# A change to a kernel

A Trainium2 kernel in Tile. Each change is traced through the code before it is run; then its result is given, and at the end why.

## The inputs

From the reference program:

~~~python
D_MODEL = 1024
BATCH = 1
SEQ = 1024
DEPTH = 1
CHUNK = 64
HEAD_DIM = 64
MIX_WIDTH = D_MODEL
A_HEADS = (MIX_WIDTH // 2) // HEAD_DIM
A_KV_HEADS = 2
A_GROUP = A_HEADS // A_KV_HEADS
A_WINDOW = 128
A_BAND_CHUNKS = -(-A_WINDOW // CHUNK) + 1
B_HEADS = (MIX_WIDTH - A_HEADS * HEAD_DIM) // HEAD_DIM
B_LEFT_CHUNKS = 8
B_BAND_CHUNKS = B_LEFT_CHUNKS + 1
B_MAX_REL = 128
D_FF = 4 * D_MODEL
EPS = 1e-6
NEG_INF = -1e30
QA_W = A_HEADS * HEAD_DIM
KA_W = A_KV_HEADS * HEAD_DIM
QB_W = B_HEADS * HEAD_DIM
PROJ_W = QA_W + 2 * KA_W + 3 * QB_W
kernel_name = "hybrid_swa_sink_chunk_relpos_block"
_drawn_inputs = setup_inputs
def setup_inputs(seed: int = 0) -> dict:
    key = jax.random.key(seed)
    ks = jax.random.split(key, 13)
    f32 = jnp.float32
    def nrm(k, shape, scale):
        return jax.random.normal(k, shape, f32) * scale
    return {
        "x": nrm(ks[0], (BATCH, SEQ, D_MODEL), 1.0),
        "norm1_g": 1.0 + nrm(ks[1], (DEPTH, D_MODEL), 0.02),
        "w_in": nrm(ks[2], (DEPTH, D_MODEL, PROJ_W), D_MODEL ** -0.5),
        "sinks_a": nrm(ks[3], (DEPTH, A_HEADS), 0.5),
        "rel_bias_b": nrm(ks[4], (DEPTH, B_HEADS, 2 * B_MAX_REL + 1), 0.1),
        "out_norm_a_g": 1.0 + nrm(ks[5], (DEPTH, QA_W), 0.02),
        "out_norm_b_g": 1.0 + nrm(ks[6], (DEPTH, QB_W), 0.02),
        "w_out": nrm(ks[7], (DEPTH, MIX_WIDTH, D_MODEL), MIX_WIDTH ** -0.5),
        "norm2_g": 1.0 + nrm(ks[8], (DEPTH, D_MODEL), 0.02),
        "w_ff1": nrm(ks[9], (DEPTH, D_MODEL, D_FF), D_MODEL ** -0.5),
        "w_ff2": nrm(ks[10], (DEPTH, D_FF, D_MODEL), D_FF ** -0.5),
        "final_norm_g": 1.0 + nrm(ks[11], (D_MODEL,), 0.02),
    }
def setup_inputs(seed=0):
    import zlib
    import numpy as np
    out = dict(_drawn_inputs(seed))
    spreads = {}
    factors = {'out_norm_a_g': 5.267, 'out_norm_b_g': 5.081, 'norm2_g': 3.961, 'final_norm_g': 2.823}
    for name, (base, spread) in spreads.items():
        noise = np.random.default_rng([zlib.crc32(name.encode()), seed]).standard_normal(out[name].shape)
        drawn = base * np.exp(spread * noise) if base else spread * noise
        out[name] = __import__('jax').numpy.asarray(drawn.astype(out[name].dtype))
    for name, factor in factors.items():
        out[name] = (out[name] * factor).astype(out[name].dtype)
    return out
~~~

## The kernel

This version passes the check below.

~~~python
from contextlib import ExitStack
import concourse.bass as bass
import concourse.tile as tile
from concourse import mybir
from concourse._compat import with_exitstack
from concourse.masks import make_identity
F32 = mybir.dt.float32
F32R = mybir.dt.float32r
AF = mybir.ActivationFunctionType
ALU = mybir.AluOpType
PSUM = bass.MemoryType.PSUM
DRAM = bass.MemoryType.DRAM
P = 128
SEQ = 1024
D = 1024
NK = D // P
TB = SEQ // P
HALF = 512
DFF = 4096
NF = DFF // P
HD = 64
EPS = 1e-6
NEG = -1e30
BIG = 3e38
QA0, KA0, VA0, QB0, KB0, VB0 = 0, 512, 640, 768, 1280, 1792
NPAGES = 35
FG = 2
LOOK_AHEAD = 2
A_FILL = 6
B_FILL = (8, 16)
POOL_NORM = ((1, 0), (1, 1))
@with_exitstack
def kernel_body(
    ctx: ExitStack,
    tc: tile.TileContext,
    x: bass.AP,
    xT: bass.AP,
    norm1_g: bass.AP,
    w_in: bass.AP,
    sinks: bass.AP,
    relb: bass.AP,
    dist: bass.AP,
    og: bass.AP,
    w_out: bass.AP,
    norm2_g: bass.AP,
    w_ff1: bass.AP,
    w_ff2: bass.AP,
    final_g: bass.AP,
    out: bass.AP,
):
    nc = tc.nc
    cp = ctx.enter_context(tc.tile_pool(name="cp", bufs=1))
    main = ctx.enter_context(tc.tile_pool(name="main", bufs=1))
    small = ctx.enter_context(tc.tile_pool(name="small", bufs=4))
    dp = ctx.enter_context(tc.tile_pool(name="dp", bufs=1, space=DRAM))
    def f(ap):
        return ap.bitcast(F32)
    def page(shape, name, dt=F32R):
        return main.tile(shape, dt, tag="pg", bufs=NPAGES, name=name)
    def stage(shape, name):
        return main.tile(shape, F32, tag="ws", bufs=3, name=name)
    ident = cp.tile([P, P], F32, name="ident")
    make_identity(nc, ident)
    ones = cp.tile([P, 1], F32, name="ones")
    nc.vector.memset(ones, 1.0)
    eps4 = cp.tile([P, 1], F32, name="eps4")
    nc.vector.memset(eps4, EPS / 4)
    nsink = cp.tile([P, 8], F32, name="nsink")
    psink = cp.tile([P, 8], F32, name="psink")
    ogc = cp.tile([P, 8], F32, name="ogc")
    g1c = cp.tile([P, 8], F32, name="g1c")
    nc.scalar.dma_start(g1c, norm1_g)
    warm = cp.tile([P, 1], F32, name="warm")
    nc.scalar.activation(warm, eps4, AF.Sqrt)
    pe_order = {"on": False, "last": None}
    def pe(ins):
        if pe_order["on"]:
            if pe_order["last"] is not None:
                dep = mybir.DependencyInfo(mybir.DependencyClass.NoSync, mybir.DependencyReason.DATA)
                tc.add_manual_dep(ins.ins, pe_order["last"], dep, reason="program order")
            pe_order["last"] = ins.ins.name
    def matmul(*args, **kw):
        pe(nc.tensor.matmul(*args, **kw))
    def transpose(*args):
        pe(nc.tensor.transpose(*args))
    def split_l(engine, lo, full, hi):
        engine.tensor_tensor(lo, full, f(hi), ALU.subtract)
    def rstd(ss, n, width, name, r=None):
        if r is None:
            r = small.tile([P, width], F32, tag=f"rs{width}", name=f"r_{name}")
        u = small.tile([P, width], F32, tag=f"ru{width}", name=f"u_{name}")
        w = small.tile([P, width], F32, tag=f"rw{width}", name=f"w_{name}")
        q = small.tile([P, width], F32, tag=f"rq{width}", name=f"q_{name}")
        nc.scalar.activation(u, ss, AF.Sqrt, bias=eps4, scale=1.0 / (4 * n))
        nc.vector.tensor_scalar(w, ss, 1.0 / (4 * n), EPS / 4, ALU.mult, ALU.add)
        nc.vector.reciprocal(q, u)
        nc.vector.tensor_tensor(w, w, q, ALU.mult)
        nc.vector.tensor_tensor(w, w, u, ALU.add)
        nc.vector.reciprocal(r, w)
        return r
    def mm3(ps, a, b, start, stop):
        matmul(ps, a[0], b[0], start=start, stop=False)
        matmul(ps, a[0], b[1], start=False, stop=False)
        matmul(ps, a[1], b[0], start=False, stop=stop)
    def load_weight(src, shape, name, low_engine, parts=1, between=()):
        st = stage(shape, f"st_{name}")
        w = [page(shape, f"w{hl}_{name}") for hl in range(2)]
        n = shape[1] // parts
        for i in range(parts):
            c = slice(i * n, (i + 1) * n)
            nc.sync.dma_start(st[:, c], src[:, c])
            nc.scalar.activation(w[0][:, c], st[:, c], AF.Copy)
            split_l(low_engine, w[1][:, c], st[:, c], w[0][:, c])
            if i < len(between):
                between[i]()
        return w
    yd = dp.tile([8, P, SEQ], F32, name="yd")
    ap_ = ExitStack()
    sp_ = ExitStack()
    sp = sp_.enter_context(tc.tile_pool(name="sp", bufs=1))
    sps = sp_.enter_context(tc.tile_pool(name="sps", bufs=1, space=PSUM))
    r1 = cp.tile([P, TB], F32, name="r1")
    R1 = page([P, SEQ], "R1", F32)
    xT_src = xT.rearrange("(k p) s -> p k s", p=P)
    nT = [[[page([P, 2, HALF], f"nT{t}{hl}{g}") for g in range(4)] for hl in range(2)] for t in range(2)]
    def load_xT(t, g):
        xs = sp.tile([P, 2, HALF], F32, tag="xs", bufs=6, name=f"xs{t}{g}")
        for k in range(2):
            nc.sync.dma_start(xs[:, k], xT_src[:, 2 * g + k, t * HALF : (t + 1) * HALF])
        for k in range(2):
            gain = g1c[:, 2 * g + k : 2 * g + k + 1]
            hi = nT[t][0][g][:, k]
            nc.scalar.activation(hi, xs[:, k], AF.Copy, scale=gain)
            nc.vector.scalar_tensor_tensor(nT[t][1][g][:, k], xs[:, k], gain, f(hi), ALU.mult, ALU.subtract)
    def token_scales(t):
        ss = small.tile([P, 4], F32, tag="ss4", name=f"ss1_{t}")
        for b in range(4):
            tb = 4 * t + b
            xs = sp.tile([P, D], F32, tag="xr", bufs=4, name=f"xr{tb}")
            nc.sync.dma_start(xs, x[tb * P : (tb + 1) * P, :])
            nc.scalar.activation(xs, xs, AF.Square, accum_out=ss[:, b : b + 1])
        c = slice(4 * t, 4 * t + 4)
        rstd(ss, D, 4, f"n1_{t}", r1[:, c])
        tp = sps.tile([P, HALF], F32, tag="r", bufs=2, name=f"r1_{t}")
        for b in range(4):
            transpose(tp[:, b * P : (b + 1) * P], r1[:, 4 * t + b : 4 * t + b + 1].to_broadcast([P, P]), ident)
        nc.scalar.activation(R1[:, t * HALF : (t + 1) * HALF], tp, AF.Copy)
    def project(acc, w, t, ks=range(NK)):
        for k in ks:
            n = [nT[t][hl][k // 2][:, k % 2, :] for hl in range(2)]
            mm3(acc, (w[0][:, k], w[1][:, k]), n, k == 0, k == NK - 1)
    def place(acc, kind, name, dst, t, psum, tag, bufs):
        st = main.tile([P, 2, HALF], F32R, tag="tst", bufs=2, name=f"ts_{name}_{t}")
        c = slice(t * HALF, (t + 1) * HALF)
        if kind == "v":
            nc.vector.tensor_tensor(f(st[:, 0]), acc, R1[:, c], ALU.mult)
            tp = psum.tile([P, 4, 2, HD], F32, tag=tag, bufs=bufs, name=f"vt_{name}_{t}")
            for b in range(4):
                transpose(tp[:, b].rearrange("p a c -> p (a c)"), f(st[:, 0, b * P : (b + 1) * P]), ident)
            hi = dst[t][:, :, :, :HD]
            nc.scalar.activation(hi, tp, AF.Copy)
            split_l(nc.vector, dst[t][:, :, :, HD:], tp, hi)
            return
        if kind[0] == "q":
            nc.vector.scalar_tensor_tensor(f(st[:, 1]), acc, HD**-0.5, R1[:, c], ALU.mult, ALU.mult)
        else:
            nc.vector.tensor_tensor(f(st[:, 1]), acc, R1[:, c], ALU.mult)
        nc.scalar.activation(st[:, 0], f(st[:, 1]), AF.Copy)
        if kind[0] == "q":
            split_l(nc.gpsimd, st[:, 1], f(st[:, 1]), st[:, 0])
            for s in range(2):
                flip = s if kind == "q" else int(kind[1])
                for hl in range(2):
                    half = hl ^ flip
                    nc.sync.dma_start(f(dst[s][half * HD : (half + 1) * HD, c]), f(st[s * HD : (s + 1) * HD, hl]))
        else:
            split_l(nc.gpsimd, dst[2][:, c], f(st[:, 1]), st[:, 0])
            for s in range(2):
                for rep in range(2):
                    nc.sync.dma_start(f(dst[s][rep * HD : (rep + 1) * HD, c]), f(st[s * HD : (s + 1) * HD, 0]))
    def proj_weight(c0, name, low_engine, *parts):
        return load_weight(w_in[:, c0 : c0 + P].rearrange("(k p) c -> p k c", p=P), [P, NK, P], name, low_engine, *parts)
    def new_q(name):
        return [page([P, SEQ], f"Q{name}{s}") for s in range(2)]
    def new_k(name):
        return [page([P, SEQ], f"K{name}{s}") for s in range(3)]
    def new_v(name):
        return [page([P, 4, 2, 2 * HD], f"V{name}{t}") for t in range(2)]
    dve, pool = nc.vector, nc.gpsimd
    KA, VA, Q = new_k("A"), new_v("A"), new_q("A0")
    first = [("k", KA0, "kA", KA), ("q0", QA0, "qA0", Q), ("v", VA0, "vA", VA)]
    wts = [proj_weight(KA0, "kA", dve, 2, (lambda: load_xT(0, 0), lambda: load_xT(0, 1)))]
    wts.append(proj_weight(QA0, "qA0", pool, 2, (lambda: load_xT(0, 2), lambda: load_xT(0, 3))))
    wts.append(proj_weight(VA0, "vA", pool))
    token_scales(0)
    for g in range(4):
        load_xT(1, g)
    token_scales(1)
    for t in range(2):
        for (kind, c0, name, dst), w in zip(first, wts):
            acc = sps.tile([P, HALF], F32, tag="ip", bufs=6, name=f"ip_{name}_{t}")
            project(acc, w, t)
            place(acc, kind, name, dst, t, sps, "r", 2)
    sp_.close()
    aps = ap_.enter_context(tc.tile_pool(name="aps", bufs=1, space=PSUM, reuse_waits="tile"))
    at = ap_.enter_context(tc.tile_pool(name="at", bufs=1, reuse_waits="tile"))
    dbase = at.tile([P, 2 * P], F32, name="dbase")
    padF = [at.tile([P, 2, 2 * P], F32R, name=f"padF{i}") for i in range(1)]
    padL = [at.tile([P, 2, 2 * P], F32R, name=f"padL{i}") for i in range(2)]
    for T in padF:
        nc.gpsimd.memset(f(T[:, :, P:]), 0.0)
    for T in padL:
        nc.gpsimd.memset(f(T[:, :, :P]), 0.0)
    pad_count = [0, 0]
    def in_proj(c0, kind, name, dst):
        w = proj_weight(c0, name, nc.gpsimd)
        yield
        for t in range(2):
            acc = aps.tile([P, HALF], F32, tag="w", bufs=3, name=f"ip_{name}_{t}")
            for k in range(NK):
                project(acc, w, t, (k,))
                if k == NK - 1:
                    place(acc, kind, name, dst, t, aps, "w", 3)
                yield
    def scores(kind, i, Q, K, flip, bias, h, S, pr, nm, sm):
        back = 1 if kind == "A" else 4
        nb = min(i, back) + 1
        k0 = i - nb + 1
        n = nb * P
        if n > 512:
            parts = [(S[:, 0, :320], 0, 320), (S[:, 1, :320], 320, 320)]
        else:
            w = max(n, 2 * P)
            parts = [(S[:, 0, :w], 0, w)]
        low = slice(flip * HD, (flip + 1) * HD)
        for hl in range(2):
            rows = low if hl else slice(0, P)
            for dst, o, w in parts:
                matmul(
                    dst, Q[rows, i * P : (i + 1) * P], K[hl][rows, k0 * P + o : k0 * P + o + w],
                    start=hl == 0, stop=hl == 1,
                )
        bs = bias[:, (back + 1 - nb) * P : (back + 1) * P]
        init = nsink[:, h : h + 1] if kind == "A" else BIG
        if n > 512:
            v = lambda a: a.rearrange("p (a b) -> p a b", a=2)
            nc.vector.tensor_tensor_reduce(v(pr[:, :n]), S[:, :, :320], v(bs), -1.0, init, ALU.add, ALU.min, nm)
        else:
            nc.vector.tensor_tensor_reduce(pr[:, :n], S[:, 0, :n], bs, -1.0, init, ALU.add, ALU.min, nm)
        nc.scalar.activation(pr[:, :n], pr[:, :n], AF.Exp, bias=nm, scale=-1.0, accum_out=sm)
        return k0, n, pr
    def stats(name):
        return [small.tile([P, 4], F32, tag=t, name=f"{t}_{name}") for t in ("nm", "sm", "rc")]
    def split_transposed(tp, T, lo, hi):
        nc.scalar.activation(T[:, 0, lo:hi], tp, AF.Copy)
        split_l(nc.vector, T[:, 1, lo:hi], tp, T[:, 0, lo:hi])
    sq = {}
    class Pair:
        def __init__(self, kind, j, Q, K, V, y=None):
            self.kind, self.j, self.Q, self.K, self.V, self.y = kind, j, Q, K, V, y
            self.m = j if kind == "A" else 4 + j
            self.bias, self.out = [], {}
        def biases(self):
            if self.bias:
                return self.bias
            for s in range(2):
                h = 2 * self.j + s
                b = at.tile([P, 5 * P], F32, tag="bias", bufs=2, name=f"b_{self.kind}{h}")
                if self.kind == "A":
                    nc.gpsimd.tensor_scalar(b[:, : 2 * P], dbase, 2.0 ** -(h + 1), None, ALU.mult)
                else:
                    nc.sync.dma_start(b, relb[h])
                    nc.gpsimd.memset(b[:HD, 5 * P - HD :], NEG)
                    nc.gpsimd.memset(b[HD:, :HD], NEG)
                self.bias.append(b)
            return self.bias
        def rows(self, t):
            if t not in self.out:
                self.out[t] = (
                    at.tile([P, HALF], F32, tag="Y", bufs=2, name=f"Y{self.m}_{t}"),
                    at.tile([P, HALF], F32, tag="yc", bufs=1, name=f"yc{self.m}_{t}"),
                )
            return self.out[t]
        def finish(self, t):
            Y, yc = self.out[t]
            c = slice(t * HALF, (t + 1) * HALF)
            if self.j == 0 and t == 0:
                sq[self.kind] = page([P, SEQ], f"sq{self.kind}", F32)
            acc = sq[self.kind][:, c]
            if self.j == 0:
                nc.gpsimd.tensor_tensor(acc, Y, Y, ALU.mult)
            else:
                nc.gpsimd.tensor_tensor(yc, Y, Y, ALU.mult)
                nc.gpsimd.tensor_tensor(acc, acc, yc, ALU.add)
            if self.y is None:
                nc.sync.dma_start(yd[self.m, :, c], Y)
            else:
                split_y(self.y, c, Y, self.m)
    class UnitA:
        def __init__(self, pair, i0):
            self.pair, self.i0, self.name = pair, i0, f"A{pair.j}_{i0}"
            self.first = [lambda s=s: self.score(s) for s in range(2)]
            self.second = [lambda: self.turn(0), lambda: self.turn(1), lambda: self.apply(0), lambda: self.apply(1)]
            self.P = {}
            self.T = {}
            self.banks = [[x for x in ((i0 - 1, (0,)), (i0 + 1, (1,))) if x[0] >= 0], [(i0, (0, 1))]]
        def score(self, s):
            p, j = self.pair, self.pair.j
            if s == 0:
                self.nm, self.sm, self.rc = stats(self.name)
                self.S = aps.tile([P, 2, 2, 2 * P], F32, tag="S", bufs=2, name=f"S_{self.name}")
            pt = at.tile([P, 5 * P], F32, tag="P", bufs=7, name=f"P_{self.name}_{s}")
            for b in range(2):
                c = slice(2 * s + b, 2 * s + b + 1)
                self.P[b, s] = scores(
                    "A", self.i0 + b, p.Q[s], (p.K[j // 2], p.K[2]), j // 2, p.biases()[s], 2 * j + s,
                    self.S[:, s, b : b + 1], pt[:, b * 2 * P : (b + 1) * 2 * P], self.nm[:, c], self.sm[:, c],
                )
            if s == 0:
                return
            es = small.tile([P, 2, 2], F32, tag="es", name=f"es_{self.name}")
            sink = psink[:, 2 * j : 2 * j + 2].unsqueeze(2).to_broadcast([P, 2, 2])
            nc.vector.tensor_tensor(es, self.nm.rearrange("p (a b) -> p a b", a=2), sink, ALU.add)
            nc.scalar.activation(es, es, AF.Exp)
            nc.vector.tensor_tensor(self.sm, self.sm, es.rearrange("p a b -> p (a b)"), ALU.add)
            nc.vector.reciprocal(self.rc, self.sm)
            for (b, s), (k0, n, q) in self.P.items():
                engine = nc.gpsimd if (b, s) in POOL_NORM else nc.vector
                engine.tensor_scalar(q[:, :n], q[:, :n], self.rc[:, 2 * s + b : 2 * s + b + 1], None, ALU.mult)
        def turn(self, u):
            tp = aps.tile([P, HALF], F32, tag="w", bufs=3, name=f"pt_{self.name}_{u}")
            T = self.T[u] = at.tile([P, 2, HALF], F32R, tag="PT", bufs=2, name=f"T_{self.name}_{u}")
            col = 0
            for kb, qs in self.banks[u]:
                for b in qs:
                    for s in range(2):
                        k0, _, q = self.P[b, s]
                        transpose(tp[:, col : col + P], q[:, (kb - k0) * P : (kb - k0 + 1) * P], ident)
                        col += P
            split_transposed(tp[:, :col], T, 0, col)
        def apply(self, u):
            p = self.pair
            if u == 0:
                self.av = aps.tile([P, 2, 2, P], F32, tag="av", bufs=1, name=f"av_{self.name}")
            av = self.av.rearrange("p a b c -> p (a b c)")
            col = 0
            for n, (kb, qs) in enumerate(self.banks[u]):
                w = 2 * P * len(qs)
                for hl in range(2):
                    matmul(
                        av[:, qs[0] * 2 * P : qs[0] * 2 * P + w], p.V[kb // 4][:, kb % 4, p.j // 2],
                        self.T[u][:, hl, col : col + w],
                        start=u == 0 and n == 0 and hl == 0, stop=u == 1 and hl == 1, skip_group_check=True,
                    )
                col += w
            if u == 0:
                return
            ym, yc = p.rows(self.i0 // 4)
            c = slice(self.i0 % 4 * P, (self.i0 % 4 + 2) * P)
            v = lambda a: a.rearrange("p (a b) -> p a b", a=2)
            for s in range(2):
                row = slice(s * HD, (s + 1) * HD)
                nc.scalar.activation(v(ym[row, c]), self.av[:HD, :, s, :], AF.Copy)
                nc.scalar.activation(v(yc[row, c]), self.av[HD:, :, s, :], AF.Copy)
            nc.gpsimd.tensor_tensor(ym[:, c], ym[:, c], yc[:, c], ALU.add)
            if self.i0 % 4 == 2:
                p.finish(self.i0 // 4)
    class UnitB:
        def __init__(self, pair, s, t):
            self.pair, self.s, self.t, self.h = pair, s, t, 2 * pair.j + s
            self.i0, self.name = 4 * t, f"B{self.h}_{t}"
            self.kbs = list(range(max(0, self.i0 - 4), self.i0 + 4))
            self.first = [lambda b=b: self.score(b) for b in range(4)]
            self.second = [lambda n=n: self.step(n) for n in range(len(self.kbs) + 1)]
            self.P = {}
            self.T = {}
        def score(self, b):
            p, h = self.pair, self.h
            if b == 0:
                self.nm, self.sm, self.rc = stats(self.name)
            c = slice(b, b + 1)
            S = aps.tile([P, 2, 512], F32, tag="S", bufs=2, name=f"S_{self.name}_{b}")
            pt = at.tile([P, 5 * P], F32, tag="P", bufs=7, name=f"P_{self.name}_{b}")
            K = (p.K[self.s], p.K[2])
            k0, n, q = self.P[self.i0 + b] = scores(
                "B", self.i0 + b, p.Q[self.s], K, self.s, p.biases()[self.s], h, S, pt, self.nm[:, c], self.sm[:, c],
            )
            nc.vector.reciprocal(self.rc[:, c], self.sm[:, c])
            nc.vector.tensor_scalar(q[:, :n], q[:, :n], self.rc[:, c], None, ALU.mult)
        def step(self, n):
            if n < len(self.kbs):
                self.turn(self.kbs[n])
            if n > 0:
                self.apply(self.kbs[n - 1])
        def span(self, kb):
            return range(max(kb, self.i0), min(kb + 4, self.i0 + 3) + 1)
        def turn(self, kb):
            qs = self.span(kb)
            w = len(qs) * P
            tp = aps.tile([P, HALF], F32, tag="w", bufs=3, name=f"pt_{self.name}_{kb}")
            for n, i in enumerate(qs):
                k0, _, q = self.P[i]
                transpose(tp[:, n * P : (n + 1) * P], q[:, (kb - k0) * P : (kb - k0 + 1) * P], ident)
            c0 = (qs[0] - self.i0) * P
            if w == P:
                front = c0 == 0
                pads = padF if front else padL
                T = pads[pad_count[front] % len(pads)]
                pad_count[front] += 1
                lo = 0 if front else P
                c0 -= lo
                split_transposed(tp[:, :w], T, lo, lo + P)
                w = 2 * P
            else:
                T = at.tile([P, 2, HALF], F32R, tag="PT", bufs=2, name=f"T_{self.name}_{kb}")
                split_transposed(tp[:, :w], T, 0, w)
            self.T[kb] = (T, c0, w)
        def apply(self, kb):
            p = self.pair
            first, last = kb == self.kbs[0], kb == self.kbs[-1]
            if first:
                self.av = aps.tile([P, HALF], F32, tag="av", bufs=1, name=f"av_{self.name}")
            T, c0, w = self.T[kb]
            for hl in range(2):
                matmul(
                    self.av[:, c0 : c0 + w], p.V[kb // 4][:, kb % 4, self.s], T[:, hl, :w],
                    start=first and hl == 0, stop=last and hl == 1, skip_group_check=True,
                )
            if not last:
                return
            ym, yc = p.rows(self.t)
            row = slice(self.s * HD, (self.s + 1) * HD)
            nc.scalar.activation(ym[row], self.av[:HD], AF.Copy)
            nc.scalar.activation(yc[row], self.av[HD:], AF.Copy)
            if self.s:
                nc.gpsimd.tensor_tensor(ym, ym, yc, ALU.add)
                p.finish(self.t)
    def split_y(y, c, src, m):
        gain = ogc[:, m : m + 1]
        nc.scalar.activation(y[0][:, c], src, AF.Copy, scale=gain)
        nc.vector.scalar_tensor_tensor(y[1][:, c], src, gain, f(y[0][:, c]), ALU.mult, ALU.subtract)
    def group_rstd(kind):
        ps = aps.tile([P, TB], F32, tag="w", bufs=3, name=f"ss_{kind}")
        for tb in range(TB):
            matmul(ps[:, tb : tb + 1], sq[kind][:, tb * P : (tb + 1) * P], ones, start=True, stop=True)
        return rstd(ps, HALF, TB, f"g{kind}")
    nc.scalar.dma_start(dbase, dist)
    nc.scalar.dma_start(ogc, og)
    nc.scalar.dma_start(psink, sinks.partition_broadcast(P))
    nc.vector.tensor_scalar(nsink, psink, -1.0, None, ALU.mult)
    def load_y(m):
        st = stage([P, SEQ], f"sty{m}")
        nc.sync.dma_start(st, yd[m])
        y = [page([P, SEQ], f"y{hl}_{m}") for hl in range(2)]
        split_y(y, slice(0, SEQ), st, m)
        return y
    def out_weight(m):
        return load_weight(w_out[m * P : (m + 1) * P, :], [P, D], f"o{m}", pool)
    hres = []
    def out_proj(ys, ws, rr, tb, dh, psum, tag, bufs, name):
        c = slice(dh * HALF, (dh + 1) * HALF)
        h = hres[tb][:, c]
        ps = psum.tile([P, HALF], F32, tag=tag, bufs=bufs, name=f"op_{name}_{tb}_{dh}")
        for q, (y, w) in enumerate(zip(ys, ws)):
            mm3(
                ps, [v[:, tb * P : (tb + 1) * P] for v in y], [v[:, c] for v in w],
                q == 0, q == 3,
            )
            if q == 3:
                nc.vector.scalar_tensor_tensor(h, ps, rr[:, tb : tb + 1], h, ALU.mult, ALU.add)
            yield
    class Filler:
        def __init__(self):
            self.queue = []
            self.due = 0.0
        def add(self, name, work):
            self.queue.append([name, work, False])
        def ready(self, n):
            for item in self.queue[:n]:
                if not item[2]:
                    next(item[1])
                    item[2] = True
        def step(self):
            while self.queue:
                self.ready(2)
                try:
                    next(self.queue[0][1])
                    return
                except StopIteration:
                    self.queue.pop(0)
        def steps(self, n):
            self.due += n
            while self.due >= 1:
                self.due -= 1
                self.step()
        def finish(self, name):
            while any(q[0] == name for q in self.queue):
                self.step()
    def interleave(unit, nexts, n_fill):
        rows = len(unit.second)
        done = 0
        for r, work in enumerate(unit.second):
            work()
            while done * rows < len(nexts) * (r + 1):
                nexts[done]()
                done += 1
            fill.steps(n_fill / rows)
    def out_proj_a():
        ys, ws = [], []
        for m in range(4):
            ys.append(load_y(m))
            ws.append(out_weight(m))
        yield
        for tb in range(TB):
            hres.append(page([P, D], f"h{tb}", F32))
            nc.sync.dma_start(hres[tb], x[tb * P : (tb + 1) * P, :])
            for dh in range(2):
                yield from out_proj(ys, ws, rA, tb, dh, aps, "w", 3, "A")
    fill = Filler()
    units = []
    Qs = [Q] + [new_q(f"A{j}") for j in range(1, 4)]
    for j in range(4):
        if j:
            fill.add(f"A{j}", in_proj(QA0 + j * P, f"q{j // 2}", f"qA{j}", Qs[j]))
        pair = Pair("A", j, Qs[j], KA, VA)
        units += [(UnitA(pair, i0), f"A{j}", A_FILL) for i0 in range(0, TB, 2)]
    y7 = [page([P, SEQ], f"y{hl}_7") for hl in range(2)]
    for j in range(4):
        Q, K, V = new_q(f"B{j}"), new_k(f"B{j}"), new_v(f"B{j}")
        fill.add(f"B{j}", in_proj(KB0 + j * P, "k", f"kB{j}", K))
        fill.add(f"B{j}", in_proj(QB0 + j * P, "q", f"qB{j}", Q))
        fill.add(f"B{j}", in_proj(VB0 + j * P, "v", f"vB{j}", V))
        pair = Pair("B", j, Q, K, V, y7 if j == 3 else None)
        units += [(UnitB(pair, s, t), f"B{j}", B_FILL[t]) for t in range(2) for s in range(2)]
    fill.add("out", out_proj_a())
    ahead = []
    def look_ahead(n):
        while len(ahead) < n and todo:
            unit, name, _ = todo.pop(0)
            fill.finish(name)
            ahead.append(unit)
            yield from unit.first
    pe_order["on"] = True
    todo = list(units)
    for piece in look_ahead(LOOK_AHEAD):
        piece()
    for unit, name, n_fill in units:
        if unit.name == "B2_0":
            rA = group_rstd("A")
        ahead.remove(unit)
        interleave(unit, list(look_ahead(LOOK_AHEAD if unit.name[0] == "A" else 1)), n_fill)
    fill.finish("out")
    pe_order["on"] = False
    rB = group_rstd("B")
    ap_.close()
    mp = ctx.enter_context(tc.tile_pool(name="mp", bufs=1, reuse_waits="tile"))
    mps = ctx.enter_context(tc.tile_pool(name="mps", bufs=1, space=PSUM, reuse_waits="tile"))
    def page2(shape, name):
        return mp.tile(shape, F32R, tag="pg2", bufs=8, name=name)
    g2b = mp.tile([P, D], F32, tag="gb", name="g2b")
    nc.sync.dma_start(g2b, norm2_g.partition_broadcast(P))
    r2 = cp.tile([P, TB], F32, name="r2")
    n2T = []
    def norm2(tb):
        h = hres[tb]
        tmp = main.tile([P, D], F32, tag="tst", bufs=2, name=f"n2_{tb}")
        nc.vector.tensor_tensor(tmp, h, g2b, ALU.mult)
        t, c = tb // 4, slice((tb % 4) * P, (tb % 4 + 1) * P)
        if tb % 4 == 0:
            new = page if t == 0 else page2
            n2T.append([[new([P, 2, HALF], f"n2T{t}{hl}{g}") for g in range(4)] for hl in range(2)])
        for g in range(2):
            tp = mps.tile([P, 4, P], F32, tag="f2", bufs=2, name=f"tp_{tb}_{g}")
            for k in range(4):
                transpose(tp[:, k, :], tmp[:, (4 * g + k) * P : (4 * g + k + 1) * P], ident)
            for q in range(2):
                hi, lo = (n2T[t][hl][2 * g + q][:, :, c] for hl in range(2))
                nc.scalar.activation(hi, tp[:, 2 * q : 2 * q + 2], AF.Copy)
                split_l(nc.vector, lo, tp[:, 2 * q : 2 * q + 2], hi)
        ss = small.tile([P, 1], F32, tag="ss", name=f"ss2_{tb}")
        junk = main.tile([P, D], F32, tag="tst", bufs=2, name=f"jk_{tb}")
        nc.scalar.activation(junk, h, AF.Square, accum_out=ss)
        nc.vector.tensor_scalar(ss, ss, 1.0 / D, EPS, ALU.mult, ALU.add)
        nc.vector.reciprocal(r2[:, tb : tb + 1], ss)
    ys, ws = [], []
    for m in range(4, 8):
        ys.append(load_y(m) if m < 7 else y7)
        ws.append(out_weight(m))
    for tb in range(TB):
        for dh in range(2):
            for _ in out_proj(ys, ws, rB, tb, dh, mps, "mm", 4, "B"):
                pass
        if tb > 0:
            norm2(tb - 1)
    norm2(TB - 1)
    def ff1(fi):
        w = load_weight(w_ff1[:, fi * P : (fi + 1) * P].rearrange("(k p) c -> p k c", p=P), [P, NK, P], f"f1_{fi}", pool)
        u = [page([P, SEQ], f"u{hl}_{fi}") for hl in range(2)]
        for t in range(2):
            ps = mps.tile([P, HALF], F32, tag="mm", bufs=4, name=f"f1_{fi}_{t}")
            for k in range(NK):
                n = [n2T[t][hl][k // 2][:, k % 2, :] for hl in range(2)]
                mm3(ps, (w[0][:, k], w[1][:, k]), n, k == 0, k == NK - 1)
            c = slice(t * HALF, (t + 1) * HALF)
            rl = mp.tile([P, HALF], F32, tag="rl", bufs=3, name=f"rl_{fi}_{t}")
            nc.scalar.activation(rl, ps, AF.Relu)
            nc.vector.scalar_tensor_tensor(rl, ps, 0.0, rl, ALU.max, ALU.mult)
            nc.scalar.activation(u[0][:, c], rl, AF.Copy)
            split_l(nc.vector, u[1][:, c], rl, u[0][:, c])
        return u
    def w2(fi):
        return load_weight(w_ff2[fi * P : (fi + 1) * P, :], [P, D], f"f2_{fi}", pool)
    gfb = []
    def ff2(us, ws, last):
        n = len(us)
        for tb in range(TB):
            h = hres[tb]
            r = r2[:, tb : tb + 1]
            name = f"{tb}_{last}"
            ps = mps.tile([P, 2, HALF], F32, tag="f2", bufs=2, name=f"f2_{name}")
            for dh in range(2):
                c = slice(dh * HALF, (dh + 1) * HALF)
                for q, (u, w) in enumerate(zip(us, ws)):
                    mm3(
                        ps[:, dh], [v[:, tb * P : (tb + 1) * P] for v in u], [v[:, c] for v in w],
                        q == 0, q == n - 1,
                    )
            if not last:
                nc.vector.scalar_tensor_tensor(h, ps.rearrange("p a b -> p (a b)"), r, h, ALU.mult, ALU.add)
                continue
            ss = small.tile([P, 2], F32, tag="ssf", name=f"ssf_{tb}")
            tmp = main.tile([P, D], F32, tag="tst", bufs=2, name=f"fo_{tb}")
            for dh in range(2):
                c = slice(dh * HALF, (dh + 1) * HALF)
                nc.vector.scalar_tensor_tensor(h[:, c], ps[:, dh], r, h[:, c], ALU.mult, ALU.add)
                nc.scalar.activation(tmp[:, c], h[:, c], AF.Square, accum_out=ss[:, dh : dh + 1])
            nc.vector.tensor_tensor(ss[:, :1], ss[:, :1], ss[:, 1:], ALU.add)
            rf = rstd(ss[:, :1], D, 1, f"nf_{tb}")
            for dh in range(2):
                c = slice(dh * HALF, (dh + 1) * HALF)
                nc.vector.scalar_tensor_tensor(tmp[:, c], h[:, c], rf, gfb[0][:, c], ALU.mult, ALU.mult)
                nc.sync.dma_start(out[tb * P : (tb + 1) * P, c], tmp[:, c])
    groups = [range(g, g + FG) for g in range(0, NF - 4, FG)] + [range(NF - 4, NF)]
    pending = None
    for g in groups:
        us = [ff1(fi) for fi in g]
        ws = [w2(fi) for fi in g]
        if pending:
            ff2(*pending, False)
        pending = (us, ws)
        if g is groups[0]:
            gfb.append(mp.tile([P, D], F32, tag="gb", name="gfb"))
            nc.sync.dma_start(gfb[0], final_g.partition_broadcast(P))
    ff2(*pending, True)
_INS = [
    "x", "xT", "norm1_g", "w_in", "sinks_a", "relb", "dist", "og", "w_out", "norm2_g", "w_ff1", "w_ff2", "final_norm_g",
]
def _lay_out(inputs):
    import numpy as np
    a = {n: np.ascontiguousarray(v) for n, v in inputs.items()}
    rel = a["rel_bias_b"][0]
    far = np.repeat(rel[:, 256:], 512, axis=1)
    ext = np.concatenate([far, rel[:, 255:0:-1]], axis=1)
    band = np.stack([ext[:, 127 - p : 127 - p + 640] for p in range(128)], axis=1)
    d = -np.abs(128 + np.arange(128)[:, None] - np.arange(256)[None, :]).astype(np.float32)
    d[:64, 192:] = NEG
    d[64:, :64] = NEG
    og = np.concatenate([a["out_norm_a_g"][0], a["out_norm_b_g"][0]]).reshape(8, 128).T
    lay = {
        "x": a["x"][0], "xT": a["x"][0].T, "norm1_g": a["norm1_g"][0].reshape(8, 128).T, "w_in": a["w_in"][0], "sinks_a": a["sinks_a"][0],
        "relb": band, "dist": d, "og": og, "w_out": a["w_out"][0], "norm2_g": a["norm2_g"][0],
        "w_ff1": a["w_ff1"][0], "w_ff2": a["w_ff2"][0], "final_norm_g": a["final_norm_g"],
    }
    return {n: np.ascontiguousarray(lay[n]) for n in _INS}
def build(arrays):
    import concourse.bacc as _bacc
    nc = _bacc.Bacc("TRN2", target_bir_lowering=False, num_devices=1)
    args = [nc.dram_tensor(f"in_{n}_dram", arrays[n].shape, F32, kind="ExternalInput").ap() for n in _INS]
    args.append(nc.dram_tensor("out_0_dram", (SEQ, D), F32, kind="ExternalOutput").ap())
    with tile.TileContext(nc, schedule_with_timeline_sim=True) as tc:
        kernel_body(tc, *args)
    return nc
def kernel(**inputs):
    from concourse.bass_utils import run_bass_kernel_spmd as _run
    arrays = _lay_out(inputs)
    nc = build(arrays)
    r = _run(nc, [{f"in_{n}_dram": v for n, v in arrays.items()}], core_ids=[0])
    return r.results[0]["out_0_dram"].reshape(1, SEQ, D)
~~~

## The check

Each version is built for the chip and then run in the instruction-level simulator with its race detector on. The run must end, and the outputs must be finite and agree with the reference within bounds. A version can fail by a data race, a semaphore race, a deadlock, NaN or inf, wrong values, a read of memory that it has not written, or a refusal by the build. The simulator fills memory that was never written with NaN and refuses most reads of bytes that still belong to an earlier tile. Tile gives a tile its slot at its first write; tiles of one tag take their slots in the order in which the code first writes them, while other ready work may be reordered; a deadlock over slots is found when the kernel is built.

## Change 1, to the kernel above

~~~diff
--- before.py
+++ after.py
@@ -154,13 +154,7 @@
         c = slice(t * HALF, (t + 1) * HALF)
         if kind == "v":
             nc.vector.tensor_tensor(f(st[:, 0]), acc, R1[:, c], ALU.mult)
-            tp = psum.tile([P, 4, 2, HD], F32, tag=tag, bufs=bufs, name=f"vt_{name}_{t}")
-            for b in range(4):
-                transpose(tp[:, b].rearrange("p a c -> p (a c)"), f(st[:, 0, b * P : (b + 1) * P]), ident)
-            hi = dst[t][:, :, :, :HD]
-            nc.scalar.activation(hi, tp, AF.Copy)
-            split_l(nc.vector, dst[t][:, :, :, HD:], tp, hi)
-            return
+            return lambda: turn_v(st, name, dst, t, psum, tag, bufs)
         if kind[0] == "q":
             nc.vector.scalar_tensor_tensor(f(st[:, 1]), acc, HD**-0.5, R1[:, c], ALU.mult, ALU.mult)
         else:
@@ -178,6 +172,13 @@
             for s in range(2):
                 for rep in range(2):
                     nc.sync.dma_start(f(dst[s][rep * HD : (rep + 1) * HD, c]), f(st[s * HD : (s + 1) * HD, 0]))
+    def turn_v(st, name, dst, t, psum, tag, bufs):
+        tp = psum.tile([P, 4, 2, HD], F32, tag=tag, bufs=bufs, name=f"vt_{name}_{t}")
+        for b in range(4):
+            transpose(tp[:, b].rearrange("p a c -> p (a c)"), f(st[:, 0, b * P : (b + 1) * P]), ident)
+        hi = dst[t][:, :, :, :HD]
+        nc.scalar.activation(hi, tp, AF.Copy)
+        split_l(nc.vector, dst[t][:, :, :, HD:], tp, hi)
     def proj_weight(c0, name, low_engine, *parts):
         return load_weight(w_in[:, c0 : c0 + P].rearrange("(k p) c -> p k c", p=P), [P, NK, P], name, low_engine, *parts)
     def new_q(name):
@@ -200,7 +201,9 @@
         for (kind, c0, name, dst), w in zip(first, wts):
             acc = sps.tile([P, HALF], F32, tag="ip", bufs=6, name=f"ip_{name}_{t}")
             project(acc, w, t)
-            place(acc, kind, name, dst, t, sps, "r", 2)
+            later = place(acc, kind, name, dst, t, sps, "r", 2)
+            if later:
+                later()
     sp_.close()
     aps = ap_.enter_context(tc.tile_pool(name="aps", bufs=1, space=PSUM, reuse_waits="tile"))
     at = ap_.enter_context(tc.tile_pool(name="at", bufs=1, reuse_waits="tile"))
@@ -215,18 +218,25 @@
     def in_proj(c0, kind, name, dst):
         w = proj_weight(c0, name, nc.gpsimd)
         yield
+        later = None
         for t in range(2):
             acc = aps.tile([P, HALF], F32, tag="w", bufs=3, name=f"ip_{name}_{t}")
             for k in range(NK):
                 project(acc, w, t, (k,))
+                if k == 2 and later:
+                    later()
                 if k == NK - 1:
-                    place(acc, kind, name, dst, t, aps, "w", 3)
+                    later = place(acc, kind, name, dst, t, aps, "w", 3)
                 yield
-    def scores(kind, i, Q, K, flip, bias, h, S, pr, nm, sm):
-        back = 1 if kind == "A" else 4
-        nb = min(i, back) + 1
-        k0 = i - nb + 1
-        n = nb * P
+        if later:
+            yield
+            yield
+            later()
+    def window(kind, i):
+        nb = min(i, 1 if kind == "A" else 4) + 1
+        return i - nb + 1, nb * P
+    def scores(kind, i, Q, K, flip, S):
+        k0, n = window(kind, i)
         if n > 512:
             parts = [(S[:, 0, :320], 0, 320), (S[:, 1, :320], 320, 320)]
         else:
@@ -240,8 +250,10 @@
                     dst, Q[rows, i * P : (i + 1) * P], K[hl][rows, k0 * P + o : k0 * P + o + w],
                     start=hl == 0, stop=hl == 1,
                 )
-        bs = bias[:, (back + 1 - nb) * P : (back + 1) * P]
-        init = nsink[:, h : h + 1] if kind == "A" else BIG
+    def exponentials(kind, i, bias, init, S, pr, nm, sm):
+        k0, n = window(kind, i)
+        w = (2 if kind == "A" else 5) * P
+        bs = bias[:, w - n : w]
         if n > 512:
             v = lambda a: a.rearrange("p (a b) -> p a b", a=2)
             nc.vector.tensor_tensor_reduce(v(pr[:, :n]), S[:, :, :320], v(bs), -1.0, init, ALU.add, ALU.min, nm)
@@ -310,10 +322,13 @@
                 self.nm, self.sm, self.rc = stats(self.name)
                 self.S = aps.tile([P, 2, 2, 2 * P], F32, tag="S", bufs=2, name=f"S_{self.name}")
             pt = at.tile([P, 5 * P], F32, tag="P", bufs=7, name=f"P_{self.name}_{s}")
+            h = 2 * j + s
+            for b in range(2):
+                scores("A", self.i0 + b, p.Q[s], (p.K[j // 2], p.K[2]), j // 2, self.S[:, s, b : b + 1])
             for b in range(2):
                 c = slice(2 * s + b, 2 * s + b + 1)
-                self.P[b, s] = scores(
-                    "A", self.i0 + b, p.Q[s], (p.K[j // 2], p.K[2]), j // 2, p.biases()[s], 2 * j + s,
+                self.P[b, s] = exponentials(
+                    "A", self.i0 + b, p.biases()[s], nsink[:, h : h + 1],
                     self.S[:, s, b : b + 1], pt[:, b * 2 * P : (b + 1) * 2 * P], self.nm[:, c], self.sm[:, c],
                 )
             if s == 0:
@@ -381,9 +396,9 @@
             c = slice(b, b + 1)
             S = aps.tile([P, 2, 512], F32, tag="S", bufs=2, name=f"S_{self.name}_{b}")
             pt = at.tile([P, 5 * P], F32, tag="P", bufs=7, name=f"P_{self.name}_{b}")
-            K = (p.K[self.s], p.K[2])
-            k0, n, q = self.P[self.i0 + b] = scores(
-                "B", self.i0 + b, p.Q[self.s], K, self.s, p.biases()[self.s], h, S, pt, self.nm[:, c], self.sm[:, c],
+            scores("B", self.i0 + b, p.Q[self.s], (p.K[self.s], p.K[2]), self.s, S)
+            k0, n, q = self.P[self.i0 + b] = exponentials(
+                "B", self.i0 + b, p.biases()[self.s], BIG, S, pt, self.nm[:, c], self.sm[:, c],
             )
             nc.vector.reciprocal(self.rc[:, c], self.sm[:, c])
             nc.vector.tensor_scalar(q[:, :n], q[:, :n], self.rc[:, c], None, ALU.mult)
@@ -439,11 +454,11 @@
         gain = ogc[:, m : m + 1]
         nc.scalar.activation(y[0][:, c], src, AF.Copy, scale=gain)
         nc.vector.scalar_tensor_tensor(y[1][:, c], src, gain, f(y[0][:, c]), ALU.mult, ALU.subtract)
-    def group_rstd(kind):
-        ps = aps.tile([P, TB], F32, tag="w", bufs=3, name=f"ss_{kind}")
+    def group_rstd(kind, psum, tag, bufs, r):
+        ps = psum.tile([P, TB], F32, tag=tag, bufs=bufs, name=f"ss_{kind}")
         for tb in range(TB):
             matmul(ps[:, tb : tb + 1], sq[kind][:, tb * P : (tb + 1) * P], ones, start=True, stop=True)
-        return rstd(ps, HALF, TB, f"g{kind}")
+        return rstd(ps, HALF, TB, f"g{kind}", r)
     nc.scalar.dma_start(dbase, dist)
     nc.scalar.dma_start(ogc, og)
     nc.scalar.dma_start(psink, sinks.partition_broadcast(P))
@@ -546,12 +561,12 @@
         piece()
     for unit, name, n_fill in units:
         if unit.name == "B2_0":
-            rA = group_rstd("A")
+            rA = group_rstd("A", aps, "w", 3, None)
         ahead.remove(unit)
         interleave(unit, list(look_ahead(LOOK_AHEAD if unit.name[0] == "A" else 1)), n_fill)
     fill.finish("out")
     pe_order["on"] = False
-    rB = group_rstd("B")
+    rB = small.tile([P, TB], F32, tag="rB", bufs=1, name="rB")
     ap_.close()
     mp = ctx.enter_context(tc.tile_pool(name="mp", bufs=1, reuse_waits="tile"))
     mps = ctx.enter_context(tc.tile_pool(name="mps", bufs=1, space=PSUM, reuse_waits="tile"))
@@ -590,7 +605,9 @@
         for dh in range(2):
             for _ in out_proj(ys, ws, rB, tb, dh, mps, "mm", 4, "B"):
                 pass
-        if tb > 0:
+        if tb == 0:
+            group_rstd("B", mps, "f2", 2, rB)
+        else:
             norm2(tb - 1)
     norm2(TB - 1)
     def ff1(fi):
~~~

### Trace

1. The hunks in order.
 - `place`, kind "v": the tail (tile `tp`, four transposes, copy, split) leaves and a lambda calling `turn_v` is returned. It touches tags "tst" (2 bufs) and "r"/"w".
 - `turn_v`: new function holding the same tail.
 - Prologue loop: `later = place(...)`, called at once.
 - `in_proj`: `later()` runs at `k == 2` of the next half, or after two extra yields.
 - `scores` is divided into `window`, `scores` (TensorE) and `exponentials` (VectorE, ScalarE).
 - `UnitA.score`: both `scores` calls precede both `exponentials` calls, on one S bank per `s`.
 - `UnitB.score`: the same split, one call each.
 - `group_rstd`: takes `psum, tag, bufs, r`.
 - Call for A: `aps, "w", 3, None`. Call for B: replaced by `rB = small.tile([P, TB], F32, tag="rB", bufs=1, name="rB")`.
 - Final projection loop: `if tb == 0: group_rstd("B", mps, "f2", 2, rB)`, otherwise `norm2(tb - 1)`.

2. `turn_v` and its names. `st`, `dst`, `t` and `psum` are passed as arguments, and the lambda captures the locals of one `place` call, so a later half cannot rebind them. `f`, `transpose`, `ident` and `split_l` are enclosing names. The q and k paths fall off the end and return None, so `if later` is false for them. In the prologue the call follows directly, so the instruction order is the old one. Closed by `if later:` / `later()`.

3. `in_proj` by hand for kind "v". At t=0, k=7, `place` writes `st[:, 0]` from `acc`, and `later` holds that `st`. At t=1, k=0,1 only matmuls are traced. At k=2, after the matmuls, `later()` traces the four transposes and the two evacuations. At k=7 a second `st` is written and `later` is replaced. After the loop come two bare yields, then `later()`, then StopIteration.
 Could the last turn be dropped? `Filler.step` pops the item only on StopIteration, which is raised after `later()` has run, and `finish(name)` loops while the name is queued. Every V half is therefore traced before a unit's `first` pieces are yielded.

4. "tst" has two slots. Could another item's `place` claim them before the held `st` is read? `ready(2)` runs only the first `next` of the second item, which ends at the yield following the weight load. It reaches no `place`. The held `st` of t=0 is read at k=2 of t=1, before the next "tst" write. No cycle of slots arises there.

5. Tag "w", 3 slots. With t=1 the accumulator occupies one slot from k=0 to k=7. `vt` takes another at k=2, and the unit's `pt_...` tiles rotate through what remains. Each `vt` or `pt` is released by ScalarE and VectorE reads needing no later TensorE instruction. The t=0 accumulator is released by the multiply with `R1`. A chain of TensorE program order therefore never waits on itself. During the old tail the accumulator's slot had just been read out, so the new pressure is one open accumulator plus transients, which the `pt` tiles already had.

6. `scores`/`exponentials` arithmetic. The old A slice for i=0: nb=1, `bias[:, 128:256]`; new: w=256, n=128, the same. For i=3: n=256, `0:256` both ways. For B: i=0 gives 512:640 both ways; i=7 gives n=640, 0:640. The return `k0, n, pr` is that of `exponentials`; its last lines remain as context. `init` was `nsink[:, h : h + 1]` or `BIG`, now passed in with h = 2*j + s.

7. One S bank for unit A. `self.S` is [P, 2, 2, 256] fp32; `S[:, s]` is 2 KiB, one bank. Now b=0 runs start=True then stop, then b=1 runs start=True in the same bank. The Trainium skill's PSUM page says the first matmul's flag clears bits over the whole bank, not the data. b=0's group is complete when b=1 starts, so its sums stay. The VectorE reads of that bank come after both groups, and Tile orders same-bank pairs. Closed by the `for b in range(2): scores(...)` loop, in which each group finishes before the next begins.

8. `group_rstd("A", aps, "w", 3, None)`: `r=None` makes `rstd` allocate from `rs8`. As before.

9. `group_rstd("B", mps, "f2", 2, rB)`: the tag "f2" is sized by [P, 2, 512], two banks; two bufs give four, and "mm" has four: eight in all. The [P, 8] tile fits. `sq["B"]` is a page of `main`, which stays open, held longer: at this point h 8, y 8, w 8 and sqB 1 make 25 of 35. `rstd` writes `rB` by `nc.vector.reciprocal(r, w)`, VectorE SBUF to SBUF, legal.

10. Who writes `rB` before it is first read? `small.tile(...)` writes nothing. The loop at tb=0 runs first `for _ in out_proj(ys, ws, rB, tb, dh, mps, "mm", 4, "B"): pass` for dh=0. The generator is drained: q=0,1,2 trace matmuls, and q=3 traces `scalar_tensor_tensor(h, ps, rr[:, tb : tb + 1], h, ...)` with `rr` = rB, column 0. dh=1 does the same. Only after the dh loop does `if tb == 0: group_rstd("B", mps, "f2", 2, rB)` trace the reciprocal writing `rB`.

11. Could Tile hoist the write ahead of the two reads? Dependencies follow the order in which instructions are traced, so a write following a read is a write-after-read and must wait for it. The TensorE work may move earlier, but the reciprocal into `rB` cannot pass the reads. No other line writes `rB`: tag "rB" is new, with one buffer, and the former `rB = group_rstd("B")` is gone. From tb=1 to 7 the reads come after the write, so only the two reads at tb=0 are bare.

12. Effect: `rB[:, 0:1]` is read with no writer and, since a slot comes with the first write, with no slot yet either. If it did reach the simulator, the bytes would be NaN fill and `hres[0]` would become NaN; the read itself comes before that. Whether the builder stops it is not shown in the printed lines.

13. Weighing. The deferred turns, the split scores and the PSUM tags close. The read of `rB` before its only write is certain on every schedule, since it stands in the traced order. The forecast is a failure by a read of memory never written, with NaN in the first token block as the secondary form.

Verdict before the run: it reads memory that it has not written, or goes out of bounds (chance of passing: 3 in 100).

### Result

The version read memory that it had not written, or went out of bounds.

~~~text
RuntimeError: Attempt to read data for sbuf tensor rB_4428 (id: 591) accessed memory that's uninitialized
~~~

## Trying a fix

Steps 10 and 12 found this: `rB_4428` is the tile `rB`, read by the two tb=0 projections before `group_rstd("B", ...)` writes it. The write must be traced before the first `q == 3`; moving only that call keeps the sums behind the opening matmuls.

~~~diff
--- before.py
+++ after.py
@@ -604,9 +604,8 @@
     for tb in range(TB):
         for dh in range(2):
-            for _ in out_proj(ys, ws, rB, tb, dh, mps, "mm", 4, "B"):
-                pass
-        if tb == 0:
-            group_rstd("B", mps, "f2", 2, rB)
-        else:
+            for q, _ in enumerate(out_proj(ys, ws, rB, tb, dh, mps, "mm", 4, "B")):
+                if tb == 0 and dh == 0 and q == 2:
+                    group_rstd("B", mps, "f2", 2, rB)
+        if tb > 0:
             norm2(tb - 1)
     norm2(TB - 1)
~~~

The third yield of the first generator comes before its `q == 3` matmuls and the `scalar_tensor_tensor`, so all sixteen reads of `rB` follow its reciprocal. The sums now run inside an open accumulation group, but they use an "f2" bank and the group an "mm" bank, so no flags are cleared. The eight banks and the 25 of 35 pages are unchanged. The remaining risk is a fault later in the run that the stopped read hid. Chance of passing: 94 in 100.

The patched version passed the check.

The pass bears out the cause and is the first full run with the deferred V turns and split scores; no part was tested alone, and the patched version was not run on a chip. The patch cures the fault. Only 9 of token block 0's 24 matmuls are now traced ahead of the sums; holding both halves after q=2 would keep 18. "so no flags are cleared" is too wide: the `start=True` sums clear their own "f2" bank's.

## Why change 1 failed

The deciding rule is Tile's: dependencies follow traced order, so a write traced after a read waits for that read and cannot supply it. A declared tile carries no values, and passing it to a generator adds none. Before the change, `rB = group_rstd("B")` stood ahead of the loop, so each read had its writer in front.

By the code a chip would be harmed too: the group B projection added to token block 0 would be scaled by whatever the slot held (not run).

The trace in hindsight. Steps 10 and 11 decided it and hold: the drained generator reaches its q=3 read ahead of the only write, and no hoisting can help.

The recounts hold: 25 of 35 pages, four plus four PSUM banks, and the bias slices 128:256, 512:640 and 0:640.

Step 12 left open whether the build would stop the read. The result settles that: the program reached the simulator, which refused the read itself. The step's remark that `rB` had no slot yet is not shown either way by the message.

Steps 3 to 7 (deferred V turns, "tst" and "w" slots, shared S bank) concern code that the patch leaves alone. The patched version's pass agrees with them, though it tests them only together.

To carry over. When a change replaces a computed tile by an empty one to be filled later, trace each generator that takes it as far as it is drained, and check that the filling call is traced before the first trip that reads it.
